# Sequence-model layer: three mixers, gated merge, convolved feed-forward

A Trainium2 kernel in raw Bass, and a series of changes to it. Each change is traced through the code, then its result is given.

The kernel runs one layer as a long row of projection tiles. Weight pieces pass through a ring of four buffers, where Scalar writes a high part, Vector a low part, and PE multiplies into four PSUM banks. Between the input tiles each compute engine calls its own `mixers(n)`, and the table `AT` gives the tile of each extra PE product of the three mixing branches. These products alternate between two PSUM pairs: `product_done` counts them as finished, and `pair_taken` counts them as read out. The scratch rows `T[0]` to `T[6]` are reused by one stage after another, ordered by named semaphores; `link` raises one on an instruction and makes the issuing engine wait for it.

## The inputs

The reference program's inputs, by name, type and shape:

~~~text
x: float32 [1, 256, 2048]
w_in: float32 [1, 2048, 10240]
norm_mix_g: float32 [1, 2048]
hg_lb_logits: float32 [1, 512]
hg_norm_g: float32 [1, 512]
s5_a_re: float32 [1, 32, 64]
s5_a_im: float32 [1, 32, 64]
s5_b_re: float32 [1, 32, 64, 16]
s5_b_im: float32 [1, 32, 64, 16]
s5_c_re: float32 [1, 32, 16, 64]
s5_c_im: float32 [1, 32, 16, 64]
s5_d: float32 [1, 512]
s5_log_dt: float32 [1, 32]
s5_w_glu: float32 [1, 512, 1024]
sb_q_g: float32 [1, 128]
sb_k_g: float32 [1, 128]
w_branch: float32 [1, 3, 512, 2048]
w_out: float32 [1, 2048, 2048]
norm_ffn_g: float32 [1, 2048]
w_up: float32 [1, 2048, 11264]
conv_w: float32 [1, 3, 11264]
w_down: float32 [1, 5632, 2048]
~~~

## The kernel

This version passes the check below. Parts that the changes do not touch are left out, as marked.

~~~python
import math
from contextlib import ExitStack
import concourse.bass as bass
from concourse import mybir
F32 = mybir.dt.float32
F32R = mybir.dt.float32r
I32 = mybir.dt.int32
U8 = mybir.dt.uint8
ALU = mybir.AluOpType
ACT = mybir.ActivationFunctionType
P = 128
D_MODEL = 2048
SEQ = 256
BW = D_MODEL // 4
HEADS = BW // P
D_FF = 256 * ((8 * D_MODEL // 3 + 255) // 256)
KT = D_MODEL // P
FT = D_FF // P
CT = BW // P
N_BRANCH = 3
S5_GROUPS, S5_STATE, S5_CH = 32, 64, 16
ST = S5_GROUPS * S5_STATE // P
EPS = 1e-6
LEVELS = 8
HG_F, HG_Q, HG_I, HG_G, S5_U, SB_Q, SB_K, SB_V = range(8)
RING = 4
PIECE = 8
BANKS = 4
DOWN_PIECES = [PIECE] * (FT // PIECE) + [FT % PIECE]
IN_TILES = 8 * CT + N_BRANCH * KT
GLU_TILES = 2 * CT
BR_TILES = N_BRANCH * KT
OUT_TILES = KT
UP_TILES = 2 * FT
DOWN_TILES = KT
GLU_T = IN_TILES
BR_T = GLU_T + GLU_TILES
OUT_T = BR_T + BR_TILES
UP_T = OUT_T + OUT_TILES
DOWN_T = UP_T + UP_TILES
GLU_P = 2 * IN_TILES
BR_P = GLU_P + GLU_TILES // 2
OUT_P = BR_P + 2 * KT
UP_P = OUT_P + 2 * OUT_TILES
DOWN_P = UP_P + 2 * UP_TILES
assert all(x % RING == 0 for x in (GLU_P, BR_P, OUT_P, UP_P, DOWN_P, GLU_T, BR_T, OUT_T, UP_T, DOWN_T))
PRODUCTS = (["norm1", "s5_bT"] + ["lev0", "lev1", "hg_vT"] + [f"lev{k}" for k in range(2, LEVELS + 1)]
            + ["hg_o", "hg_ss", "q_ss", "k_ss", "sb_vT", "z0", "z1", "within0", "within1", "sb_o"]
            + ["bu0", "bu1", "bu2", "s5_y0", "bu3", "bu4", "s5_y1", "bu5", "bu6", "s5_y2", "bu7", "s5_y3", "norm2"])
M = {name: m for m, name in enumerate(PRODUCTS)}
AT = {"norm1": 6, "s5_bT": 8, "hg_vT": 14, "hg_o": 29, "hg_ss": 30, "q_ss": 34, "k_ss": 34, "sb_vT": 35,
      "z0": 38, "z1": 38, "within0": 41, "within1": 41, "sb_o": 44}
AT.update({f"lev{k}": 11 + 2 * k for k in range(LEVELS + 1)})
AT.update({f"bu{k}": 47 + 3 * k for k in range(8)})
AT.update({f"s5_y{c}": 54 + 6 * c for c in range(4)})
TABLE_AT = [42, 47, 54, 60]
HEAD_ORDER = [("x", 0), ("w", 0), ("x", 1), ("w", 1), ("x", 2), ("x", 3), ("w", 2), ("w", 3)]
MAGIC = 12582912.0
LN2 = math.log(2.0)
LN2_HI = 0.693359375
COARSE = 3072.0
TWO_PI = 6.283185307179586
TWO_PI_HI = 6.28125
BELOW_PI = 3.1415925
def layer(nc, xT, w_in, w_glu, w_br, w_out, w_up, w_down, norm_mix, norm_ffn, hg_gain, s5_small, s5_b, s5_c,
          s5_skip, sb_gain, conv, out):
    ctx = ExitStack()
    with ctx:
        def sb(name, shape, dt=F32, scope=None):
            return (scope or ctx).enter_context(nc.sbuf_tensor(name, shape, dt))
        raw = [sb(f"raw{s}", [P, PIECE * P]) for s in range(RING)]
        w_hi = [sb(f"w_hi{s}", [P, PIECE * P], F32R) for s in range(RING)]
        w_lo = [sb(f"w_lo{s}", [P, PIECE * P], F32R) for s in range(RING)]
        half = [sb(f"half{s}", [P, SEQ]) for s in range(2)]
        ones = sb("ones", [P, P])
        eye = sb("eye", [P, P])
        upper = sb("upper", [P, P])
        lower = sb("lower", [P, P])
        level_mask = sb("level_mask", [P, LEVELS, P], U8)
        gain_mix = sb("gain_mix", [P, KT])
        gain_ffn = sb("gain_ffn", [P, KT])
        gain_hg = sb("gain_hg", [P, HEADS])
        gain_sb = sb("gain_sb", [P, 2])
        skip_s5 = sb("skip_s5", [P, CT])
        half_pi = sb("half_pi", [P, 1])
        taps = sb("taps", [P, UP_TILES, 3])
        rstd = sb("rstd", [P, SEQ])
# ... lines 88 to 102 left out
        s5_t = sb("s5_t", [P, 13, ST], F32, early)
        s5_bT = sb("s5_bT", [P, 2, CT, P], F32, early)
        s5_cT = sb("s5_cT", [P, 2, ST, 2, S5_CH], F32, early)
        time_f = sb("time_f", [P, SEQ], F32, early)
# ... lines 107 to 122 left out
        def group(g):
            return proj0[:, g, :, :] if g < 5 else proj1[:, g - 5, :, :]
        def proj(n):
            return group(n // CT)[:, n % CT, :] if n < 8 * CT else gates[:, n - 8 * CT, :]
        def flat(x):
            return x.rearrange("p a b -> p (a b)")
        T = [tmp[:, i, :] for i in range(7)]
        T4 = [t.rearrange("p (c t) -> p c t", c=4) for t in T]
        T2 = [tmp[:, i, :].rearrange("p (s t) -> p s t", t=P) for i in range(7)]
        bank = [ctx.enter_context(nc.psum_tensor(f"bank{b}", [P, 512], F32)) for b in range(BANKS)]
        pair = [ctx.enter_context(nc.psum_tensor(f"pair{b}", [P, 1024], F32)) for b in range(2)]
        def product(name):
            return pair[M[name] % 2]
        sems = {}
        def S(name):
            if name not in sems:
                sems[name] = ctx.enter_context(nc.semaphore(name))
            return sems[name]
        raw_landed = [S(f"raw_landed{s}") for s in range(RING)]
        hi_ready, lo_ready, piece_used = S("hi_ready"), S("lo_ready"), S("piece_used")
# ... lines 143 to 145 left out
        counts = {}
        def link(eng, ins, name):
            counts[name] = counts.get(name, 0) + 1
            ins.then_inc(S(name), 1)
            eng.wait_ge(S(name), counts[name])
        def wait_product(eng, name):
            eng.wait_ge(product_done, M[name] + 1)
        def taken(ins, name):
            return ins.then_inc(pair_taken[M[name] % 2], 1)
        def wait_taken(eng, name):
            eng.wait_ge(pair_taken[M[name] % 2], M[name] // 2 + 1)
# ... lines 157 to 159 left out
            def load(p, c, src, width=PIECE * P):
                if not (isinstance(p, int) and p < RING):
                    sp.wait_ge(lo_ready, p - (RING - 1))
                sp.dma_start(raw[c % RING][:, 0:width], src).then_inc(raw_landed[c % RING], 16)
# ... lines 164 to 198 left out
        def _(pe):
# ... lines 200 to 210 left out
            def bank_free(n):
                if not (isinstance(n, int) and n < BANKS):
                    pe.wait_ge(tile_summed, n - (BANKS - 1))
            def start_product(name):
                m = M[name]
                if m >= 2:
                    pe.wait_ge(pair_taken[m % 2], m // 2)
                return product(name)
            def fp32_product(name, ops):
                out_ = start_product(name)
                for (p0, p1, c0, c1), lhsT, rhs, start, stop in ops:
                    mm = pe.matmul(out_[p0:p1, c0:c1], lhsT, rhs, start=start, stop=stop, skip_group_check=True)
                mm.then_inc(product_done, 1)
            def transposes(name, blocks):
                out_ = start_product(name)
                for i, b in enumerate(blocks):
                    mm = pe.transpose(out_[:, i * P:(i + 1) * P], b, eye[:, :])
                mm.then_inc(product_done, 1)
            def level(k):
# ... lines 230 to 234 left out
                else:
                    pe.wait_ge(S("hg_factors"), 2 * k)
                    W = T4[4 + k % 2]
# ... lines 238 to 243 left out
            def mixers(n):
# ... lines 245 to 247 left out
                if n == AT["s5_bT"]:
                    pe.wait_ge(S("s5_bb"), 4)
                    transposes("s5_bT", [T[1][:, (4 * r + c) * P:(4 * r + c + 1) * P] for r in range(2) for c in range(CT)])
                for k in range(LEVELS + 1):
# ... lines 252 to 266 left out
                for name, sem, src in (("hg_ss", None, T[1]), ("q_ss", "q_sq", T[0]), ("k_ss", "k_sq", T[1])):
                    if n == AT[name]:
                        if sem:
                            pe.wait_ge(S(sem), 1)
                        else:
                            wait_taken(pe, "hg_o")
                        fp32_product(name, [((0, P, c * 512, (c + 1) * 512), ones[:, :], src[:, c * 512:(c + 1) * 512], True, True)
                                            for c in range(2)])
# ... lines 275 to 296 left out
                if n == AT["sb_o"]:
                    pe.wait_ge(S("sb_w"), 4)
                    wait_taken(pe, "sb_vT")
                    v = group(HG_Q).rearrange("p c (b t) -> p (c b) t", b=2)
                    w = tmp[:, 0:2, :].rearrange("p a b -> p (a b)")
# ... lines 302 to 308 left out
                for k in range(8):
                    if n == AT[f"bu{k}"]:
                        if k == 0:
                            wait_taken(pe, "s5_bT")
                            pe.wait_ge(tile_scaled, CT * (S5_U + 1))
                        ops = []
# ... lines 315 to 327 left out
            def a_in_block(n, k):
                if n == 0:
                    pe.wait_ge(S("a_in_lo"), k + 1)
                return a_in[:, k, :, :]
# ... lines 332 to 346 left out
            def branch_tile(i, j):
                t = 3 * j
                for b, (c, lo, src) in enumerate(((0, 0, o_hg), (0, CT, o_sb), (1, 0, o_s5))):
                    n = i * (3 * RING) + (BR_T + t + b)
                    bank_free(n)
                    if b == 2:
                        pe.wait_ge(S("o_s5_lo"), CT)
                    mm = piece((t + b) % BANKS, i * (2 * RING) + (BR_P + 2 * j + c) if b != 1 else None, 2 * j + c,
                               range(lo, lo + CT), lambda k: src[:, k, :, :], True, True)
                    mm.then_inc(S("br_first") if b == 0 else piece_used, 1)
            with pe.Fori(0, KT // RING) as i:
                for j in range(RING):
                    branch_tile(i, j)
            def after(sem, j, k, src):
                if j == 0:
                    pe.wait_ge(S(sem), k + 1)
                return src[:, k, :, :]
            with pe.Fori(0, OUT_TILES // BANKS) as i:
                for j in range(BANKS):
# ... lines 366 to 370 left out
            def up_body(i):
                for j in range(BANKS):
# ... lines 373 to 377 left out
                    if isinstance(i, int) and j == 0:
                        pe.wait_ge(S("x1_sq_sum"), KT)
                        fp32_product("norm2", [((0, P, 0, SEQ), ones[:, :], root[:, :], True, True)])
            up_body(0)
            with pe.Fori(1, UP_TILES // BANKS) as i:
# ... lines 383 to 396 left out
        HG_FF, HG_QQ, HG_II, HG_GG, UU, SQ, SK = (group(g) for g in (HG_F, HG_Q, HG_I, HG_G, S5_U, SB_Q, SB_K))
        Z = tmp[:, 0:2, :].rearrange("p a b -> p (a b)")[:, 0:1536]
        LOG1P = tmp[:, 2:4, :].rearrange("p a b -> p (a b)")[:, 0:1536]
        SOFTP = tmp[:, 4:6, :].rearrange("p a b -> p (a b)")[:, 0:1536]
        def halves(x, h):
            v = x.rearrange("p c (n r t) -> p (c n) r t", r=2, t=h)
            return v[:, :, 0, :], v[:, :, 1, :]
        def bc(x, shape):
            return x.broadcast_to(shape)
        def s5_tables(g):
            return (T4[2], T4[3]) if g % 2 == 0 else (T4[0], T4[1])
        def s5_slice(k):
            return slice(2 * (k % 2), 2 * (k % 2) + 2)
        SIDX = {n: i for i, n in enumerate(("dt", "mag", "theta", "turns", "turns_lo", "r", "cos", "sin", "t1", "t2", "t3", "zr", "zi"))}
        def s5v(name):
            return s5_t[:, SIDX[name], :]
        @block.scalar
        def _(act_e):
            def hi(i, per, p0, blocks=PIECE):
                p, s = i * per + p0, p0 % RING
                act_e.wait_ge(raw_landed[s], i * (16 * per // RING) + 16 * (p0 // RING + 1))
                if not (isinstance(p, int) and p < RING):
                    act_e.wait_ge(piece_used, p - (RING - 1))
                act_e.activation(w_hi[s][:, 0:blocks * P], raw[s][:, 0:blocks * P], ACT.Copy).then_inc(hi_ready, 1)
            def copy_half(n, j, done, value):
                act_e.wait_ge(done, value)
                if not (isinstance(n, int) and n < 2):
                    act_e.wait_ge(tile_summed, n - 1)
                act_e.activation(half[j % 2][:, :], bank[j % BANKS][:, SEQ:2 * SEQ], ACT.Copy).then_inc(half_copied, 1)
            def run(name, out_, in_, func, **kw):
                link(act_e, act_e.activation(out_, in_, func, **kw), name)
            def rough_root(name, y, v):
                act_e.wait_ge(S(name + "_var"), 1)
                run(name + "_root", y, v, ACT.Ln)
                run(name + "_root", y, y, ACT.Exp, scale=-0.5)
            def sigmoid_gates(b):
                act_e.wait_ge(tile_scaled, 8 * CT + 4 * (b + 1))
                g = flat(gates[:, 4 * b:4 * b + 4, :])
                act_e.activation(g, g, ACT.Sigmoid).then_inc(S("gate_ready"), 1)
            def mixers(n):
                if n == 4:
                    act_e.wait_ge(S("s5_r"), 1)
                    run("s5_sin", s5v("sin"), s5v("r"), ACT.Sin)
                    run("s5_absr", s5v("t2"), s5v("r"), ACT.Abs)
                    run("s5_cos", s5v("cos"), s5v("t2"), ACT.Sin, scale=-1.0, bias=half_pi[:, 0:1])
                    c_im = s5_cT[:, 1, :, :, :].rearrange("p s a c -> p (s a c)")
                    run("s5_cT_signed", c_im, c_im, ACT.Copy, scale=-1.0)
                if n == AT["norm1"] + 1:
                    rough_root("norm1", root[:, :], var[:, :])
                if n == AT["s5_bT"] + 1:
                    wait_product(act_e, "s5_bT")
                    taken(act_e.activation(s5_bT[:, :, :, :].rearrange("p r c s -> p (r c s)"), product("s5_bT")[:, :], ACT.Copy), "s5_bT")
                if n == 9:
                    act_e.wait_ge(S("s5_bb"), 4)
                    act_e.wait_ge(tile_scaled, CT * (HG_F + 1))
                    f = flat(HG_FF)
                    run("hg_abs", T[0], f, ACT.Abs)
                    run("hg_exp", T[0], T[0], ACT.Exp, scale=-1.0)
                    run("hg_ln", T[0], T[0], ACT.Ln, bias=1.0)
                if n == 11:
                    act_e.wait_ge(S("hg_sp"), 1)
                    run("hg_k", T[2], T[2], ACT.Exp, scale=-1.0)
                for k in range(1, LEVELS + 1):
                    if n == AT[f"lev{k}"]:
                        if k == 1:
                            act_e.wait_ge(S("hg_lf"), 1)
                            act_e.wait_ge(S("hg_ex0"), 1)
                        else:
                            act_e.wait_ge(S("hg_segments"), 2 * (k - 1))
                        if k > 2:
                            wait_product(act_e, f"lev{k - 2}")
                        W = halves(T4[4 + k % 2], 2 ** (k - 1))
                        act_e.activation(W[1], halves(T4[1], 2 ** (k - 1))[1], ACT.Exp).then_inc(S("hg_decay"), 1)
                        act_e.activation(W[0], halves(T4[3], 2 ** (k - 1))[0], ACT.Exp).then_inc(S("hg_decay"), 1)
                if n == AT["hg_vT"] + 1:
                    wait_product(act_e, "hg_vT")
                    taken(act_e.activation(flat(HG_FF), product("hg_vT")[:, :], ACT.Copy), "hg_vT")
                if n == AT["hg_o"] + 1:
                    wait_product(act_e, "hg_o")
                    run("hg_o_out", flat(HG_II), product("hg_o")[:, :], ACT.Copy)
                    taken(act_e.activation(T[1], product("hg_o")[:, :], ACT.Square), "hg_o")
                    act_e.wait_ge(tile_scaled, CT * (HG_G + 1))
                    run("hg_sig", T[5], flat(HG_GG), ACT.Sigmoid)
                if n == AT["hg_ss"] + 1:
                    rough_root("hg", T[3], T[2])
                if n == AT["q_ss"]:
                    act_e.wait_ge(tile_scaled, CT * (SB_K + 1))
                    wait_product(act_e, "hg_ss")
                    run("q_sq", T[0], flat(SQ), ACT.Square)
                    run("k_sq", T[1], flat(SK), ACT.Square)
                if n == AT["q_ss"] + 1:
                    rough_root("q", T[3], T[2])
                if n == AT["sb_vT"] + 1:
                    rough_root("k", T[6], T[5])
                    wait_product(act_e, "sb_vT")
                    taken(act_e.activation(flat(HG_QQ), product("sb_vT")[:, :], ACT.Copy), "sb_vT")
                if n == AT["z0"] + 1:
                    for hh in range(2):
# ... lines 495 to 508 left out
                for g in range(4):
                    if n == TABLE_AT[g] + 3:
# ... lines 511 to 513 left out
                        run("s5_table", flat(cos), flat(cos), ACT.Abs)
                        run("s5_table", flat(cos), flat(cos), ACT.Sin, scale=-6.283185, bias=half_pi[:, 0:1])
                if n == 74:
                    act_e.wait_ge(S("s5_y"), CT)
# ... lines 518 to 550 left out
            def glu_gate(m):
                act_e.wait_ge(tile_summed, GLU_T + 2 * m + 2)
                act_e.activation(HG_QQ[:, m, :], HG_QQ[:, m, :], ACT.Sigmoid).then_inc(S("glu_sig"), 1)
            def glu_split(m):
                act_e.wait_ge(S("glu_out"), m + 1)
                act_e.activation(o_s5[:, m, 0, :], HG_FF[:, m, :], ACT.Copy).then_inc(S("o_s5_hi"), 1)
# ... lines 557 to 565 left out
            def merged_hi(u, j):
                act_e.wait_ge(S("merged"), u + 1)
                act_e.activation(a_in[:, u, 0, :], merged[:, j % 2, :], ACT.Copy).then_inc(S("merged_hi"), 1)
# ... lines 569 to 601 left out
            def tap2(t, j):
                act_e.wait_ge(S("up_scaled"), t + 1)
                if not (isinstance(t, int) and t < 4):
                    act_e.wait_ge(S("act_lo"), (t - 2) // 2 if isinstance(t, int) else conv_base(t, j))
                act_e.activation(convd[:, j % 4, :], padded[:, j % 2, 2:], ACT.Copy, scale=taps[:, t, 2:3]).then_inc(S("tap2"), 1)
# ... lines 607 to 626 left out
            def tap2_at(i, j):
                t = i * BANKS + j
                act_e.wait_ge(S("up_scaled"), t + 1)
                if not (isinstance(i, int) and t < 4):
                    act_e.wait_ge(S("act_lo"), i * 2 + (j // 2 - 1))
                act_e.activation(convd[:, j % 4, :], padded[:, j % 2, 2:], ACT.Copy, scale=taps[:, t, 2:3]).then_inc(S("tap2"), 1)
            def hidden_hi(q, j):
                act_e.wait_ge(S("hidden"), q + 1)
                act_e.activation(act[:, q, 0, :], convd[:, (j - 2) % 4, :], ACT.Copy).then_inc(S("act_hi"), 1)
            ups(0, False)
            with act_e.Fori(1, UP_TILES // BANKS - 1) as i:
                ups(i, False)
            ups(UP_TILES // BANKS - 1, True)
            tap2_at(UP_TILES // BANKS, -1)
            act_e.wait_ge(S("conv_done"), UP_TILES)
            act_e.activation(silu[:, :], convd[:, 2, :], ACT.Silu).then_inc(S("silu_done"), 1)
            hidden_hi(FT - 1, 1)
            def downs(i, last):
                n_p = len(DOWN_PIECES)
                for j in range(BANKS):
                    for c in range(n_p):
                        p = j * n_p + RING + c
                        if not last or p < BANKS * n_p:
                            hi(i, BANKS * n_p, DOWN_P + p, DOWN_PIECES[p % n_p])
                    copy_half(i * BANKS + (DOWN_T + j), j, piece_used, i * (BANKS * n_p) + (DOWN_P + n_p * (j + 1)))
            with act_e.Fori(0, DOWN_TILES // BANKS - 1) as i:
                downs(i, False)
            downs(DOWN_TILES // BANKS - 1, True)
        @block.vector
        def _(ve):
            def lo(i, per, p0, blocks=PIECE):
                p, s = i * per + p0, p0 % RING
                ve.wait_ge(hi_ready, p + 1)
                w = slice(0, blocks * P)
                ve.tensor_tensor(w_lo[s][:, w], raw[s][:, w], w_hi[s][:, w].bitcast(F32), ALU.subtract).then_inc(lo_ready, 1)
            def add_halves(n, j, dest):
                ve.wait_ge(half_copied, n + 1)
                ve.tensor_tensor(dest, bank[j % BANKS][:, 0:SEQ], half[j % 2][:, :], ALU.add).then_inc(tile_summed, 1)
            def tt(name, out_, a, b, op):
                link(ve, ve.tensor_tensor(out_, a, b, op), name)
            def ts(name, out_, a, s1, s2, op0, op1=None):
                ins = ve.tensor_scalar(out_, a, s1, None, op0) if op1 is None else ve.tensor_scalar(out_, a, s1, s2, op0, op1)
                link(ve, ins, name)
            def stt(name, out_, a, s_, b, op0, op1):
                link(ve, ve.scalar_tensor_tensor(out_, a, s_, b, op0, op1), name)
            def inverse_root(name, v, y, t):
                ve.wait_ge(S(name + "_root"), 2)
                tt(name + "_newton", t, y, y, ALU.mult)
                stt(name + "_newton", t, t, -0.5, v, ALU.mult, ALU.mult)
                stt(name + "_rstd", y, t, 1.5, y, ALU.add, ALU.mult)
            def token_norm(name):
                ve.wait_ge(S(name + "_root"), 2)
                tt(name + "_newton", rstd[:, :], root[:, :], root[:, :], ALU.mult)
                stt(name + "_newton", rstd[:, :], rstd[:, :], -0.5, var[:, :], ALU.mult, ALU.mult)
                stt(name + "_rstd", rstd[:, :], rstd[:, :], 1.5, root[:, :], ALU.add, ALU.mult)
            def mean(name, out_, of):
                wait_product(ve, name)
                n_feat = D_MODEL if name.startswith("norm") else P
                taken(ve.tensor_scalar(out_, product(name)[:, 0:of], 1.0 / n_feat, EPS, ALU.mult, ALU.add), name)
                wait_taken(ve, name)
            def exact_exp(out_, x):
                c, n_, r, p = "s5_setup", s5v("t1"), s5v("t2"), s5v("t3")
                ts(c, n_, x, 1.0 / LN2, MAGIC, ALU.mult, ALU.add)
                ts(c, n_, n_, MAGIC, None, ALU.subtract)
                stt(c, r, n_, -LN2_HI, x, ALU.mult, ALU.add)
                stt(c, r, n_, -(LN2 - LN2_HI), r, ALU.mult, ALU.add)
                ts(c, p, r, 1.0 / math.factorial(8), None, ALU.mult)
                for d in range(7, 0, -1):
                    stt(c, p, p, 1.0 / math.factorial(d), r, ALU.add, ALU.mult)
                bits = s5v("r").bitcast(I32)
                ts(c, n_, n_, -126.0, 127.0, ALU.max, ALU.min)
                ts(c, bits, n_, 127.0, None, ALU.add)
                ts(c, bits, bits, 23, None, ALU.logical_shift_left)
                stt(c, out_, p, 1.0, s5v("r"), ALU.add, ALU.mult)
            def s5_decay(part):
                if part == 0:
                    ve.wait_ge(S("s5_landed"), 16 * 11)
                    exact_exp(s5v("dt"), s5_in[:, 2, :])
                    tt("s5_setup", s5v("zr"), s5_in[:, 0, :], s5v("dt"), ALU.mult)
                else:
                    exact_exp(s5v("mag"), s5v("zr"))
            def s5_angle():
                c, li = "s5_setup", s5_in[:, 1, :]
                tt(c, s5v("theta"), li, s5v("dt"), ALU.mult)
                ts(c, s5v("t3"), s5v("theta"), 1.0 / TWO_PI, MAGIC, ALU.mult, ALU.add)
                ts(c, s5v("t3"), s5v("t3"), MAGIC, None, ALU.subtract)
                stt(c, s5v("theta"), s5v("t3"), -TWO_PI_HI, s5v("theta"), ALU.mult, ALU.add)
                stt(c, s5v("theta"), s5v("t3"), -(TWO_PI - TWO_PI_HI), s5v("theta"), ALU.mult, ALU.add)
                ts(c, s5v("turns"), s5v("theta"), 1.0 / TWO_PI, None, ALU.mult)
                ts(c, s5v("turns_lo"), s5v("turns"), COARSE, COARSE, ALU.add, ALU.subtract)
                tt(c, s5v("t3"), s5v("turns"), s5v("turns_lo"), ALU.subtract)
                ts(c, s5v("turns"), s5v("turns_lo"), 0.0, None, ALU.add)
                ts(c, s5v("turns_lo"), s5v("t3"), 0.0, None, ALU.add)
                ts("s5_r", s5v("r"), s5v("theta"), BELOW_PI, -BELOW_PI, ALU.min, ALU.max)
            def s5_input_gain():
                c, lr, li = "s5_setup", s5_in[:, 0, :], s5_in[:, 1, :]
                ve.wait_ge(S("s5_cos"), 1)
                tt(c, s5v("cos"), s5v("cos"), s5v("mag"), ALU.mult)
                ts(c, s5v("cos"), s5v("cos"), 1.0, None, ALU.subtract)
                tt(c, s5v("sin"), s5v("sin"), s5v("mag"), ALU.mult)
                tt(c, s5v("t1"), lr, lr, ALU.mult)
                tt(c, s5v("t2"), li, li, ALU.mult)
                tt(c, s5v("t1"), s5v("t1"), s5v("t2"), ALU.add)
                link(ve, ve.reciprocal(s5v("t3"), s5v("t1")), c)
                tt(c, s5v("t1"), s5v("cos"), lr, ALU.mult)
                tt(c, s5v("t2"), s5v("sin"), li, ALU.mult)
                tt(c, s5v("t1"), s5v("t1"), s5v("t2"), ALU.add)
                tt(c, s5v("zr"), s5v("t1"), s5v("t3"), ALU.mult)
                tt(c, s5v("t1"), s5v("sin"), lr, ALU.mult)
                tt(c, s5v("t2"), s5v("cos"), li, ALU.mult)
                tt(c, s5v("t1"), s5v("t1"), s5v("t2"), ALU.subtract)
                tt(c, s5v("zi"), s5v("t1"), s5v("t3"), ALU.mult)
            def s5_input_weights(r):
                c = "s5_setup"
                b = T[0].rearrange("p (r s c) -> p r s c", r=4, c=S5_CH)
                full = [P, ST, S5_CH]
                zr, zi = (bc(s5v(x).unsqueeze(2), full) for x in ("zr", "zi"))
                out_ = T[1].rearrange("p (r s g c) -> p r s g c", r=2, s=ST, g=2)
                tt(c, b[:, 2], b[:, r], zr, ALU.mult)
                tt(c, b[:, 3], b[:, 1 - r], zi, ALU.mult)
                for g in range(2):
                    rows = slice(64 * g, 64 * g + 64)
                    tt("s5_bb", out_[rows, r, :, g, :], b[rows, 2], b[rows, 3], ALU.add if r else ALU.subtract)
            def masks():
                ve.wait_ge(S("iota"), 3)
                diff, xor = T[4][:, 0:P].bitcast(I32), T[4][:, P:2 * P].bitcast(I32)
                row = T[4][:, 2 * P:3 * P].bitcast(I32)
                link(ve, ve.memset(half_pi[:, :], TWO_PI / 4), "masks")
                link(ve, ve.tensor_tensor(xor, xor, row, ALU.bitwise_xor), "masks")
                ts("masks", eye[:, :], diff, 0.0, None, ALU.is_equal)
                ts("masks", upper[:, :], diff, 0.0, None, ALU.is_gt)
                ts("masks", lower[:, :], diff, 0.0, None, ALU.is_lt)
                for k in range(1, LEVELS):
                    stt("masks", level_mask[:, k, :], xor, float(2 ** (k - 1)), upper[:, :], ALU.is_ge, ALU.mult)
            def mixers(n):
                if n == 1:
                    masks()
                if n == 2 or n == 3:
                    s5_decay(n - 2)
                if n == 4:
                    s5_angle()
                if n == 5:
                    s5_input_gain()
                if n == 6 or n == 7:
                    s5_input_weights(n - 6)
                if n == AT["norm1"] + 1:
                    mean("norm1", var[:, :], SEQ)
                    ve.nop().then_inc(S("norm1_var"), 1)
                    token_norm("norm1")
                if n == 10:
                    ve.wait_ge(S("hg_ln"), 1)
                    wait_product(ve, "s5_bT")
                    f = flat(HG_FF)
                    stt("hg_sp", T[2], f, 0.0, T[0], ALU.max, ALU.add)
                    stt("hg_lf", T[1], f, 0.0, T[0], ALU.min, ALU.subtract)
                    link(ve, ve.memset(T[3], 0.0), "hg_ex0")
                for k in range(1, LEVELS + 1):
                    if n == AT[f"lev{k}"]:
                        W = halves(T4[4 + k % 2], 2 ** (k - 1))
                        ve.wait_ge(S("hg_decay"), 2 * k)
                        ve.tensor_tensor(W[1], W[1], halves(HG_QQ, 2 ** (k - 1))[1], ALU.mult).then_inc(S("hg_factors"), 1)
                        ve.tensor_tensor(W[0], W[0], halves(T4[2], 2 ** (k - 1))[0], ALU.mult).then_inc(S("hg_factors"), 1)
                full = [P, 8, P]
                for k in range(LEVELS + 1):
                    if n == AT[f"lev{k}"] + 1:
                        wait_product(ve, f"lev{k}")
                        ps = product(f"lev{k}").rearrange("p (s t) -> p s t", t=P)
                        if k == 0:
                            ins = ve.tensor_tensor(T2[6], ps, bc(eye[:, :].unsqueeze(1), full), ALU.mult)
                        elif k < LEVELS:
                            ins = ve.copy_predicated(T2[6], bc(level_mask[:, k:k + 1, :], full), ps)
                        else:
                            ins = ve.tensor_copy(T[0][:, 0:512], product("lev8")[:, 0:512])
                        taken(ins, f"lev{k}")
                        wait_taken(ve, f"lev{k}")
                if n == AT["hg_ss"] + 1:
                    mean("hg_ss", T[2], 1024)
                    ve.nop().then_inc(S("hg_var"), 1)
                if n == AT["hg_ss"] + 2:
                    inverse_root("hg", T[2], T[3], T[4])
                if n == AT["hg_ss"] + 3:
                    ve.wait_ge(S("hg_sig"), 1)
                    tt("hg_norm", flat(HG_GG), flat(HG_GG), T[5], ALU.mult)
                    tt("hg_norm", flat(HG_II), flat(HG_II), T[3], ALU.mult)
                    for c in range(HEADS):
                        stt("hg_out", HG_GG[:, c, :], HG_II[:, c, :], gain_hg[:, c:c + 1], HG_GG[:, c, :], ALU.mult, ALU.mult)
                if n == AT["q_ss"] + 1:
                    mean("q_ss", T[2], 1024)
                    ve.nop().then_inc(S("q_var"), 1)
                    mean("k_ss", T[5], 1024)
                    ve.nop().then_inc(S("k_var"), 1)
                if n == AT["q_ss"] + 2:
                    inverse_root("q", T[2], T[3], T[4])
                    ts("sb_gain", gain_sb[:, 0:1], gain_sb[:, 0:1], P ** -0.5, None, ALU.mult)
                    stt("q_normed", flat(SQ), flat(SQ), gain_sb[:, 0:1], T[3], ALU.mult, ALU.mult)
                if n == AT["q_ss"] + 3:
                    inverse_root("k", T[5], T[6], T[4])
                    stt("k_normed", flat(SK), flat(SK), gain_sb[:, 1:2], T[6], ALU.mult, ALU.mult)
                def causal(name, x):
                    for hh in range(2):
                        for at, step in ((0, SEQ), (512, P)):
                            v = x[:, 768 * hh + at:768 * hh + at + 2 * step].rearrange("p (i t) -> p i t", i=2)[:, :, 0:P]
                            tt(name, v, v, bc(upper[:, :].unsqueeze(1), [P, 2, P]), ALU.mult)
                if n == AT["z0"] + 2:
                    ve.wait_ge(S("sb_ln"), 1)
                    stt("sb_sp", SOFTP, Z, 0.0, LOG1P, ALU.max, ALU.add)
                    stt("sb_ls", Z, Z, 0.0, LOG1P, ALU.min, ALU.subtract)
                    causal("sb_masked", SOFTP)
                if n == AT["within0"] + 1:
                    for hh in range(2):
                        wait_product(ve, f"within{hh}")
                        z = Z[:, 768 * hh:768 * (hh + 1)]
                        taken(ve.tensor_tensor(z, z, product(f"within{hh}")[:, 0:768], ALU.subtract), f"within{hh}")
                if n == AT["within0"] + 2:
                    ve.wait_ge(S("sb_wexp"), 1)
                    causal("sb_w", Z)
                for g in range(4):
                    if n == TABLE_AT[g] + 2:
                        ve.wait_ge(S("s5_phase"), 3 * (g + 1))
                        cos, sin = s5_tables(g)
                        for i in range(4):
                            s_ = 4 * g + i
                            stt("s5_phase2", cos[:, i, :], time_f[:, :], s5v("turns_lo")[:, s_:s_ + 1], cos[:, i, :], ALU.mult, ALU.add)
                        ts("s5_phase2", flat(sin), flat(cos), MAGIC, MAGIC, ALU.add, ALU.subtract)
                        tt("s5_phase2", flat(cos), flat(cos), flat(sin), ALU.subtract)
                for k in range(8):
                    if n == AT[f"bu{k}"] + 1:
# ... lines 854 to 866 left out
                        tt("s5_rot", y_re, y_re, t0, ALU.add)
                        tt("s5_rot", y_im, y_im, t1, ALU.subtract)
                        for y in (y_re, y_im):
                            for i in range(2):
                                v = y[:, i, :]
                                link(ve, ve.tensor_tensor_scan(v, bc(s5v("mag")[:, 2 * k + i:2 * k + i + 1], [P, SEQ]), v,
                                                               0.0, ALU.mult, ALU.add), "s5_scan")
                for c in range(CT):
# ... lines 875 to 895 left out
            for kind, k in HEAD_ORDER:
# ... lines 897 to 899 left out
                for c in range(4 * k, 4 * k + 4):
                    ve.wait_ge(S("a_in_hi"), c + 1)
                    ve.scalar_tensor_tensor(a_in[:, c, 1, :], x_first[:, c, :], gain_mix[:, c:c + 1], a_in[:, c, 0, :].bitcast(F32),
                                            ALU.mult, ALU.subtract).then_inc(S("a_in_lo"), 1)
            for n in range(IN_TILES):
                for p in (2 * n + 4, 2 * n + 5):
# ... lines 906 to 908 left out
            def glu_split(m):
                ve.wait_ge(S("o_s5_hi"), m + 1)
                ve.tensor_tensor(o_s5[:, m, 1, :], HG_FF[:, m, :], o_s5[:, m, 0, :].bitcast(F32), ALU.subtract)\
                    .then_inc(S("o_s5_lo"), 1)
# ... lines 913 to 921 left out
            def merged_lo(u, j):
                ve.wait_ge(S("merged_hi"), u + 1)
                ve.tensor_tensor(a_in[:, u, 1, :], merged[:, j % 2, :], a_in[:, u, 0, :].bitcast(F32), ALU.subtract)\
                    .then_inc(S("merged_lo"), 1)
# ... lines 926 to 944 left out
            def outs(i, last):
                for j in range(BANKS):
# ... lines 947 to 957 left out
                    ve.scalar_tensor_tensor(h2[:, t, 1, :], x1[:, t, :], gain_ffn[:, bass.ds(t, 1)], h2[:, t, 0, :].bitcast(F32),
                                            ALU.mult, ALU.subtract).then_inc(S("h2_lo"), 1)
            with ve.Fori(0, OUT_TILES // BANKS - 1) as i:
                outs(i, False)
            outs(OUT_TILES // BANKS - 1, True)
            def conv(i, j):
                t = i * BANKS + j
                ve.wait_ge(S("tap2"), t + 1)
                c = convd[:, j % 4, :]
                ve.scalar_tensor_tensor(c, padded[:, j % 2, 1:SEQ + 1], taps[:, t, 1:2], c, ALU.mult, ALU.add).then_inc(S("tap1"), 1)
                ve.wait_ge(S("tap1"), t + 1)
                ve.scalar_tensor_tensor(c, padded[:, j % 2, 0:SEQ], taps[:, t, 0:1], c, ALU.mult, ALU.add).then_inc(S("conv_done"), 1)
            def hidden(q, j):
                ve.wait_ge(S("silu_done"), q + 1)
                c = convd[:, (j - 2) % 4, :]
                ve.tensor_tensor(c, silu[:, :], c, ALU.mult).then_inc(S("hidden"), 1)
            def hidden_lo(q, j):
                ve.wait_ge(S("act_hi"), q + 1)
                ve.tensor_tensor(act[:, q, 1, :], convd[:, (j - 2) % 4, :], act[:, q, 0, :].bitcast(F32), ALU.subtract)\
                    .then_inc(S("act_lo"), 1)
# ... lines 978 to 1024 left out
        def _(pool):
            def tt(name, out_, a, b, op):
                link(pool, pool.tensor_tensor(out_, a, b, op), name)
            b = T[0].rearrange("p (r x) -> p r x", r=4)
# ... lines 1029 to 1047 left out
            def scale(n):
                if n == 0:
                    pool.wait_ge(S("norm1_rstd"), 1)
                pool.wait_ge(tile_summed, n + 1)
                pool.tensor_tensor(proj(n), proj(n), rstd[:, :], ALU.mult).then_inc(tile_scaled, 1)
            def mixers(n):
                for k in range(1, LEVELS):
                    if n == AT[f"lev{k}"]:
                        pool.wait_ge(S("hg_decay"), 2 * k)
                        h = 2 ** (k - 1)
                        pre, suf = halves(T4[1], h), halves(T4[3], h)
                        shape = [P, 1024 // (2 * h), h]
                        tt("hg_segments", suf[0], suf[0], bc(pre[1][:, :, h - 1:h], shape), ALU.add)
                        tt("hg_segments", pre[1], pre[1], bc(pre[0][:, :, h - 1:h], shape), ALU.add)
                for g in range(4):
                    if n == TABLE_AT[g]:
                        cos, sin = s5_tables(g)
                        if g == 0:
                            pool.wait_ge(S("sb_ls"), 1)
                        if g == 1:
                            wait_product(pool, "sb_o")
                        tt("s5_phase", cos, bc(time_f[:, :].unsqueeze(1), [P, 4, SEQ]),
                           bc(s5v("turns")[:, 4 * g:4 * g + 4].unsqueeze(2), [P, 4, SEQ]), ALU.mult)
                        link(pool, pool.tensor_scalar(flat(sin), flat(cos), MAGIC, MAGIC, ALU.add, ALU.subtract), "s5_phase")
                        tt("s5_phase", flat(cos), flat(cos), flat(sin), ALU.subtract)
                for k in range(8):
                    if n == AT[f"bu{k}"] + 2:
                        pool.wait_ge(S("s5_scan"), 4 * (k + 1))
                        c = k // 2
                        if k % 2 == 0 and c > 0:
                            wait_product(pool, f"s5_y{c - 1}")
                        cos, sin = (t[:, s5_slice(k), :].rearrange("p a b -> p (a b)") for t in s5_tables(c))
                        h = slice(512 * (k % 2), 512 * (k % 2) + 512)
                        y_re, y_im = T[4][:, h], T[5][:, h]
                        t0, t1 = (proj1[:, 2, 2 * i:2 * i + 2, :].rearrange("p a b -> p (a b)") for i in range(2))
                        x = [proj1[:, r, s5_slice(k), :].rearrange("p a b -> p (a b)") for r in range(2)]
                        tt("s5_unrot", t0, y_re, cos, ALU.mult)
                        tt("s5_unrot", t1, y_im, sin, ALU.mult)
                        tt("s5_x", x[0], t0, t1, ALU.subtract)
                        tt("s5_unrot", t0, y_re, sin, ALU.mult)
                        tt("s5_unrot", t1, y_im, cos, ALU.mult)
                        tt("s5_x", x[1], t0, t1, ALU.add)
# ... lines 1090 to 1123 left out
            def up_scale(i):
                for j in range(2):
                    t = i * 2 + j
                    pool.wait_ge(tile_summed, i * 2 + (UP_T + j + 1))
                    if not isinstance(i, int):
                        pool.wait_ge(S("conv_done"), t - 1)
                    pool.tensor_tensor(padded[:, j, 2:], sum_u[:, j, :], rstd[:, :], ALU.mult).then_inc(S("up_scaled"), 1)
# ... lines 1131 to 1137 left out
def kernel(**inputs):
# ... lines 1139 to 1143 left out
    def tiles(w, cols):
        return w.reshape(-1, P, w.shape[1] // P, P).transpose(2, 1, 0, 3)[cols]
    def pieces(w, cols):
        t = tiles(w, cols)
        return np.ascontiguousarray(t.reshape(len(cols), P, 2, width).transpose(0, 2, 1, 3).reshape(-1, P, width))
    def columns(v):
        return np.ascontiguousarray(v.reshape(-1, P).T)
# ... lines 1151 to 1156 left out
    def states(v):
        v = v.reshape((ST, P) + v.shape[2:])
        return v.transpose((1, 0) + tuple(range(2, v.ndim)))
# ... lines 1160 to 1180 left out
    for name, v in arrays.items():
        arrays[name] = v = np.ascontiguousarray(v)
        args.append(nc.dram_tensor(name, v.shape, mybir.dt.from_np(v.dtype), kind="ExternalInput").ap())
    args.append(nc.dram_tensor("out", (KT // BANKS, P, BANKS, SEQ), F32, kind="ExternalOutput").ap())
# ... lines 1185 to 1189 left out
~~~

## The check

Each version is built for the chip and then run in the instruction-level simulator with its race detector on. The run must end, and the outputs must be finite and agree with the reference within bounds. A version can fail by a data race (a PSUM bank conflict among them), a semaphore race, a deadlock, NaN or inf, wrong values, a read of memory that it has not written, or a refusal by the build. The simulator fills memory that was never written with NaN and refuses most reads of bytes that still belong to an earlier tile.

## Change 1, to the kernel above

This one passes the check and is taken as given; a later change starts from it.

~~~diff
--- before.py
+++ after.py
@@ -447,7 +447,6 @@
                     wait_product(act_e, "s5_bT")
                     taken(act_e.activation(s5_bT[:, :, :, :].rearrange("p r c s -> p (r c s)"), product("s5_bT")[:, :], ACT.Copy), "s5_bT")
                 if n == 9:
-                    act_e.wait_ge(S("s5_bb"), 4)
                     act_e.wait_ge(tile_scaled, CT * (HG_F + 1))
                     f = flat(HG_FF)
                     run("hg_abs", T[0], f, ACT.Abs)
@@ -744,23 +743,28 @@
                 out_ = T[1].rearrange("p (r s g c) -> p r s g c", r=2, s=ST, g=2)
                 tt(c, b[:, 2], b[:, r], zr, ALU.mult)
                 tt(c, b[:, 3], b[:, 1 - r], zi, ALU.mult)
+                ve.wait_ge(S("s5_zero"), 2)
                 for g in range(2):
                     rows = slice(64 * g, 64 * g + 64)
                     tt("s5_bb", out_[rows, r, :, g, :], b[rows, 2], b[rows, 3], ALU.add if r else ALU.subtract)
-            def masks():
+            def masks(of_levels):
                 ve.wait_ge(S("iota"), 3)
                 diff, xor = T[4][:, 0:P].bitcast(I32), T[4][:, P:2 * P].bitcast(I32)
                 row = T[4][:, 2 * P:3 * P].bitcast(I32)
-                link(ve, ve.memset(half_pi[:, :], TWO_PI / 4), "masks")
+                if not of_levels:
+                    ts("masks", eye[:, :], diff, 0.0, None, ALU.is_equal)
+                    return
                 link(ve, ve.tensor_tensor(xor, xor, row, ALU.bitwise_xor), "masks")
-                ts("masks", eye[:, :], diff, 0.0, None, ALU.is_equal)
                 ts("masks", upper[:, :], diff, 0.0, None, ALU.is_gt)
                 ts("masks", lower[:, :], diff, 0.0, None, ALU.is_lt)
                 for k in range(1, LEVELS):
                     stt("masks", level_mask[:, k, :], xor, float(2 ** (k - 1)), upper[:, :], ALU.is_ge, ALU.mult)
             def mixers(n):
                 if n == 1:
-                    masks()
+                    link(ve, ve.memset(half_pi[:, :], TWO_PI / 4), "half_pi")
+                    masks(False)
+                if n == 9:
+                    masks(True)
                 if n == 2 or n == 3:
                     s5_decay(n - 2)
                 if n == 4:
~~~

## Change 2, to the kernel above

This one passes the check and is taken as given; a later change starts from it.

~~~diff
--- before.py
+++ after.py
@@ -48,7 +48,7 @@
             + ["hg_o", "hg_ss", "q_ss", "k_ss", "sb_vT", "z0", "z1", "within0", "within1", "sb_o"]
             + ["bu0", "bu1", "bu2", "s5_y0", "bu3", "bu4", "s5_y1", "bu5", "bu6", "s5_y2", "bu7", "s5_y3", "norm2"])
 M = {name: m for m, name in enumerate(PRODUCTS)}
-AT = {"norm1": 6, "s5_bT": 8, "hg_vT": 14, "hg_o": 29, "hg_ss": 30, "q_ss": 34, "k_ss": 34, "sb_vT": 35,
+AT = {"norm1": 5, "s5_bT": 7, "hg_vT": 14, "hg_o": 29, "hg_ss": 30, "q_ss": 34, "k_ss": 34, "sb_vT": 35,
       "z0": 38, "z1": 38, "within0": 41, "within1": 41, "sb_o": 44}
 AT.update({f"lev{k}": 11 + 2 * k for k in range(LEVELS + 1)})
 AT.update({f"bu{k}": 47 + 3 * k for k in range(8)})
@@ -447,7 +447,6 @@
                     wait_product(act_e, "s5_bT")
                     taken(act_e.activation(s5_bT[:, :, :, :].rearrange("p r c s -> p (r c s)"), product("s5_bT")[:, :], ACT.Copy), "s5_bT")
                 if n == 9:
-                    act_e.wait_ge(S("s5_bb"), 4)
                     act_e.wait_ge(tile_scaled, CT * (HG_F + 1))
                     f = flat(HG_FF)
                     run("hg_abs", T[0], f, ACT.Abs)
@@ -736,17 +735,18 @@
                 tt(c, s5v("t2"), s5v("cos"), li, ALU.mult)
                 tt(c, s5v("t1"), s5v("t1"), s5v("t2"), ALU.subtract)
                 tt(c, s5v("zi"), s5v("t1"), s5v("t3"), ALU.mult)
-            def s5_input_weights(r):
+            def s5_input_weights():
                 c = "s5_setup"
                 b = T[0].rearrange("p (r s c) -> p r s c", r=4, c=S5_CH)
                 full = [P, ST, S5_CH]
                 zr, zi = (bc(s5v(x).unsqueeze(2), full) for x in ("zr", "zi"))
                 out_ = T[1].rearrange("p (r s g c) -> p r s g c", r=2, s=ST, g=2)
-                tt(c, b[:, 2], b[:, r], zr, ALU.mult)
-                tt(c, b[:, 3], b[:, 1 - r], zi, ALU.mult)
-                for g in range(2):
-                    rows = slice(64 * g, 64 * g + 64)
-                    tt("s5_bb", out_[rows, r, :, g, :], b[rows, 2], b[rows, 3], ALU.add if r else ALU.subtract)
+                for r, (x, y, op) in enumerate(((0, 1, ALU.subtract), (1, 0, ALU.add))):
+                    tt(c, b[:, 2], b[:, x], zr, ALU.mult)
+                    tt(c, b[:, 3], b[:, y], zi, ALU.mult)
+                    for g in range(2):
+                        rows = slice(64 * g, 64 * g + 64)
+                        tt("s5_bb", out_[rows, r, :, g, :], b[rows, 2], b[rows, 3], op)
             def masks():
                 ve.wait_ge(S("iota"), 3)
                 diff, xor = T[4][:, 0:P].bitcast(I32), T[4][:, P:2 * P].bitcast(I32)
@@ -767,8 +767,8 @@
                     s5_angle()
                 if n == 5:
                     s5_input_gain()
-                if n == 6 or n == 7:
-                    s5_input_weights(n - 6)
+                if n == 6:
+                    s5_input_weights()
                 if n == AT["norm1"] + 1:
                     mean("norm1", var[:, :], SEQ)
                     ve.nop().then_inc(S("norm1_var"), 1)
~~~

## Change 3, on top of change 1

~~~diff
--- before.py
+++ after.py
@@ -48,7 +48,7 @@
             + ["hg_o", "hg_ss", "q_ss", "k_ss", "sb_vT", "z0", "z1", "within0", "within1", "sb_o"]
             + ["bu0", "bu1", "bu2", "s5_y0", "bu3", "bu4", "s5_y1", "bu5", "bu6", "s5_y2", "bu7", "s5_y3", "norm2"])
 M = {name: m for m, name in enumerate(PRODUCTS)}
-AT = {"norm1": 6, "s5_bT": 8, "hg_vT": 14, "hg_o": 29, "hg_ss": 30, "q_ss": 34, "k_ss": 34, "sb_vT": 35,
+AT = {"norm1": 6, "s5_bT": 9, "hg_vT": 14, "hg_o": 29, "hg_ss": 30, "q_ss": 34, "k_ss": 34, "sb_vT": 35,
       "z0": 38, "z1": 38, "within0": 41, "within1": 41, "sb_o": 44}
 AT.update({f"lev{k}": 11 + 2 * k for k in range(LEVELS + 1)})
 AT.update({f"bu{k}": 47 + 3 * k for k in range(8)})
@@ -447,6 +447,7 @@
                     wait_product(act_e, "s5_bT")
                     taken(act_e.activation(s5_bT[:, :, :, :].rearrange("p r c s -> p (r c s)"), product("s5_bT")[:, :], ACT.Copy), "s5_bT")
                 if n == 9:
+                    act_e.wait_ge(S("s5_bb"), 4)
                     act_e.wait_ge(tile_scaled, CT * (HG_F + 1))
                     f = flat(HG_FF)
                     run("hg_abs", T[0], f, ACT.Abs)
~~~

The change moves the `s5_bT` transposes from `n == 8` to `n == 9`, and with them the Scalar copy to `n == 10`, and restores the Scalar wait on `s5_bb` before `hg_abs`. Two things are to be checked: whether `hg_lf` overwrites `T[1]` only after the transposes have read it, and whether the later `s5_bT` product and its copy leave every wait on `product_done` and `pair_taken` reachable.

The transposes read `T[1]` as eight blocks of 128 columns, and `product_done` rises on the last. The TensorE page of the Trainium skill states that matmuls complete in program order, so that one increment covers all eight. `s5_bT` is product 1, and Vector at `n == 10` still passes `wait_product(ve, "s5_bT")`, a count of 2, before `hg_lf` writes `T[1]`. `hg_abs` now precedes Scalar's own product wait, and the restored `s5_bb` wait for 4 holds it behind the last read of `T[0]`. `masks(True)`, also at tile 9, leaves `eye` alone.

Tiles 6, 9 and 11 keep `norm1`, `s5_bT` and `lev0` in product order. Product 1 skips the `pair_taken` wait because `m >= 2` is false, and needs only `s5_bb` at 4, raised by Vector's tile 7. Scalar's tile 9 needs that count and `tile_scaled` at 4, which hangs on `norm1_rstd` from Vector's tile 7. Scalar then reaches tile 10, sees `product_done` at 2, copies, and raises `pair_taken[1]` to 1, as product 3, `lev1`, requires. Nothing in that chain waits for `hg_lf`, so no circle closes.

Verdict: it passes the check.

Result: the version passed the check.

## Change 4, on top of change 2

~~~diff
--- before.py
+++ after.py
@@ -775,7 +775,6 @@
                     token_norm("norm1")
                 if n == 10:
                     ve.wait_ge(S("hg_ln"), 1)
-                    wait_product(ve, "s5_bT")
                     f = flat(HG_FF)
                     stt("hg_sp", T[2], f, 0.0, T[0], ALU.max, ALU.add)
                     stt("hg_lf", T[1], f, 0.0, T[0], ALU.min, ALU.subtract)
~~~

The change removes the Vector engine's wait for the `s5_bT` product at `n == 10`, which leaves the wait on `hg_ln` in front of `hg_sp` and `hg_lf`. Two things are to be checked: whether reaching `hg_ln` implies that the `s5_bT` transposes have finished reading `T[1]` before `hg_lf` overwrites it, and whether `T[2]` has no pending reader or writer when `hg_sp` writes it.

In the version it starts from, `AT["s5_bT"]` is 7, so Scalar runs `wait_product(act_e, "s5_bT")` at tile 8 and needs `product_done` at 2. At tile 9 it issues `hg_abs`, `hg_exp` and `hg_ln`, each through `run`, which links them one after another. `hg_ln` can therefore reach 1 only after Scalar has seen the second product. PE puts that increment on the last of eight transposes of `T[1]`. A PE transpose is a matmul, and the Trainium skill's TensorE page has matmuls ending in program order, so all eight blocks have been read. `hg_lf` comes after `ve.wait_ge(S("hg_ln"), 1)` and overwrites `T[1]` behind its last reader.

For `T[2]` the same chain counts. The removed line demanded `product_done` at 2, and `hg_ln` at 1 already contains that demand, so every PE access that the line kept away from `hg_sp` is still kept away. On the other side, `hg_k` reads and rewrites `T[2]` at `n == 11` only after `act_e.wait_ge(S("hg_sp"), 1)`. The write of `T[2]` is ordered in both directions.

Verdict: it passes the check.

Result: the version passed the check.

## Change 5, to the kernel above

~~~diff
--- before.py
+++ after.py
@@ -744,6 +744,7 @@
                 out_ = T[1].rearrange("p (r s g c) -> p r s g c", r=2, s=ST, g=2)
                 tt(c, b[:, 2], b[:, r], zr, ALU.mult)
                 tt(c, b[:, 3], b[:, 1 - r], zi, ALU.mult)
+                ve.wait_ge(S("s5_zero"), 2)
                 for g in range(2):
                     rows = slice(64 * g, 64 * g + 64)
                     tt("s5_bb", out_[rows, r, :, g, :], b[rows, 2], b[rows, 3], ALU.add if r else ALU.subtract)
@@ -751,7 +752,6 @@
                 ve.wait_ge(S("iota"), 3)
                 diff, xor = T[4][:, 0:P].bitcast(I32), T[4][:, P:2 * P].bitcast(I32)
                 row = T[4][:, 2 * P:3 * P].bitcast(I32)
-                link(ve, ve.memset(half_pi[:, :], TWO_PI / 4), "masks")
                 link(ve, ve.tensor_tensor(xor, xor, row, ALU.bitwise_xor), "masks")
                 ts("masks", eye[:, :], diff, 0.0, None, ALU.is_equal)
                 ts("masks", upper[:, :], diff, 0.0, None, ALU.is_gt)
@@ -760,6 +760,8 @@
                     stt("masks", level_mask[:, k, :], xor, float(2 ** (k - 1)), upper[:, :], ALU.is_ge, ALU.mult)
             def mixers(n):
                 if n == 1:
+                    link(ve, ve.memset(half_pi[:, :], TWO_PI / 4), "half_pi")
+                if n == 9:
                     masks()
                 if n == 2 or n == 3:
                     s5_decay(n - 2)
~~~

The change moves all of `masks` from `n == 1` to `n == 9`, leaves the `half_pi` memset at `n == 1` under its own semaphore, and adds a Vector wait on `s5_zero` in `s5_input_weights`. Two things are to be checked: whether `T[4]` keeps its index patterns until `masks` reads them, and whether `eye` is written before every transpose that reads it, those of `s5_bT` included.

`masks` reads `diff`, `xor` and `row` from `T[4]` after `ve.wait_ge(S("iota"), 3)`, now at `n == 9`. The level pass takes `T[4]` as `T4[4 + k % 2]` at `k == 2`, tile 15. Scalar is then past `hg_lf`, which Vector raises at `n == 10`, after the linked mask instructions. The index patterns are intact when they are read. `half_pi` is still written at `n == 1`, ahead of the `s5_r` that Scalar awaits before its sines.

`eye` is an operand of every block in `transposes`. At `n == 8` PE issues those of `s5_bT`. They are product 1, so `start_product` waits for nothing, and the one condition is `pe.wait_ge(S("s5_bb"), 4)`. Vector raises `s5_bb` twice at `n == 6` and twice at `n == 7`. The write of `eye` now stands at `n == 9` in Vector's order, behind the fourth increment, the `norm1` arithmetic of tile 7 and all of tile 8. A count of 4 therefore says nothing about `eye`. PE passes its wait and the first transpose reads an `eye` that has never been written.

Verdict: it reads memory that it has not written, or goes out of bounds.

Result: the version read memory that it had not written, or went out of bounds.

~~~text
RuntimeError: Attempt to read data for sbuf tensor eye (id: 21) accessed memory that's uninitialized
~~~
